# A change to a kernel

A Trainium2 kernel in raw Bass. Each change is traced through the code before it is run; then its result is given, and at the end why.

## The inputs

From the reference program:

~~~python
D_MODEL = 1024
BATCH = 1
SEQ = 1024
DEPTH = 1
GRID_W = 64
CTX_LEN = 256
HEAD_DIM = 64
A_HEADS = 8
A_KV_HEADS = 2
A_WINDOW = 128
A_BLOCK = 128
B_HEADS = 8
NA_MAX_KH = 8
NA_KW = 16
NA_ROW_BLOCK = 2
A_WIDTH = A_HEADS * HEAD_DIM
A_KV_WIDTH = A_KV_HEADS * HEAD_DIM
B_WIDTH = B_HEADS * HEAD_DIM
MIX_WIDTH = A_WIDTH + B_WIDTH
IN_COLS = A_WIDTH + 2 * A_KV_WIDTH + 3 * B_WIDTH
FFN_HIDDEN = -(-8 * D_MODEL // (3 * 256)) * 256
N_MOD = 6
ROPE_BASE = 10000.0
EPS = 1e-6
CHUNK = 64
D_MIX = D_MODEL
D_A = D_MIX // 2
D_B = D_MIX - D_A
A_HEADS_2 = 4
A_HEAD_DIM = D_A // A_HEADS_2
B_HEADS_2 = 4
B_DK = D_B // 2
B_DV = D_B
B_HEAD_K = B_DK // B_HEADS_2
B_HEAD_V = B_DV // B_HEADS_2
B_GATE_RANK = 16
B_GATE_TAU = 16.0
D_FF = 4 * D_MODEL
D_IN = 2 * D_A + 2 * B_DK + 2 * B_DV + B_GATE_RANK
_drawn_inputs = setup_inputs
def setup_inputs(seed=0):
    out = dict(first_inputs(seed))
    for name, value in second_inputs(seed + 1).items():
        if name != "x":
            out[name + "_2"] = value
    return out
def setup_inputs(seed=0):
    import zlib
    import numpy as np
    out = dict(_drawn_inputs(seed))
    spreads = {}
    factors = {'norm1_g': 4.218,
     'qn_a': 8.0,
     'kn_a': 8.0,
     'sink_a': 8.0,
     'qn_b': 8.0,
     'kn_b': 8.0,
     'rpb_b': 8.0,
     'on_a': 3.521,
     'on_b': 3.519,
     'norm2_g': 2.826,
     'gmlp_ln_g_2': 19.262,
     'gmlp_ln_b_2': 45.446,
     'gla_out_g_2': 10.122,
     'gmlp_bs_2': 8.0,
     'gmlp_out_g_2': 6.361,
     'post_mix_g_2': 2.957,
     'pre_ff_g_2': 2.773,
     'post_ff_g_2': 3.1}
    for name, (base, spread) in spreads.items():
        noise = np.random.default_rng([zlib.crc32(name.encode()), seed]).standard_normal(out[name].shape)
        drawn = base * np.exp(spread * noise) if base else spread * noise
        out[name] = __import__('jax').numpy.asarray(drawn.astype(out[name].dtype))
    for name, factor in factors.items():
        out[name] = (out[name] * factor).astype(out[name].dtype)
    return out
~~~

## The kernel

This version passes the check below. Parts that the changes do not touch are left out, as marked.

~~~python
from contextlib import ExitStack
import numpy as np
import concourse.bass as bass
from concourse import mybir
F32 = mybir.dt.float32
F32R = mybir.dt.float32r
ALU = mybir.AluOpType
ACT = mybir.ActivationFunctionType
AX_X = mybir.AxisListType.X
ds = bass.ds
P = 128
D = 1024
S = 1024
# ... lines 14 to 38 left out
def program(nc, t, out):
# ... lines 40 to 53 left out
    ident = fixed("ident", [P])
# ... lines 55 to 81 left out
    w_hi = at("w_hi", [2, 2048], F32R, ring + 8192)
    w_lo = at("w_lo", [2, 2048], F32R, ring + 8192 * 3)
# ... lines 84 to 130 left out
    with ctx:
        ps = ctx.enter_context(nc.psum_tensor("ps", [P, 8, 512], F32))
# ... lines 133 to 179 left out
        def load_weights(sp, p, source, dst=None):
# ... lines 181 to 219 left out
        def norm_tile(pool, j, before, width, groups=1):
            cols = slice(groups * j, groups * j + groups)
# ... lines 222 to 228 left out
            pool.tensor_tensor(rstd[:, cols], msq[:, cols], neg_half[:, cols], ALU.pow).then_inc(rs_done, 1)
        def sum_tile(act, j, before, source):
# ... lines 231 to 234 left out
            act.activation(junk[:, :], source, ACT.Square, accum_out=sumsq[:, j:j + 1]).then_inc(ss_done, 1)
# ... lines 236 to 246 left out
        def turn_tile(pe, j, b, before, bank0=4, step=2):
# ... lines 248 to 256 left out
        def turned_hi(act, j, b, before, bank0=4, at=0, step=2):
            act.wait_ge(tr_done, before + 1)
            act.wait_ge(tr_done, before + j + 1)
            act.activation(tile_cols(ht_hi, j + at), turned(b, bank0, step), ACT.Copy).then_inc(th_done, 1)
        def turned_lo(dve, j, b, before, bank0=4, at=0, step=2):
            dve.wait_ge(th_done, before + j + 1)
            dve.tensor_tensor(tile_cols(ht_lo, j + at), turned(b, bank0, step), tile_cols(ht_hi, j + at).bitcast(F32), ALU.subtract).then_inc(tl_done, 1)
        def norms_pool(pool, n, before, width, groups=1, shift=None, shifts=0):
# ... lines 265 to 275 left out
        def turn_act(act, n, before, used, at=0):
# ... lines 277 to 281 left out
        def turn_dve(dve, n, before, source, gain, shifted=False, at=0):
# ... lines 283 to 298 left out
        def split_hi(act, p, slot, used=None):
# ... lines 300 to 304 left out
            act.activation(w_hi[:, slot, :], staged(p)[:, :], ACT.Copy).then_inc(w_hi_done, 1)
        def split_lo(dve, p, slot):
            dve.wait_ge(w_hi_done, p + 1)
            dve.tensor_tensor(w_lo[:, slot, :], staged(p)[:, :], w_hi[:, slot, :].bitcast(F32), ALU.subtract).then_inc(w_lo_done, 1)
        def rows_pe(pe, p, slot, tiles, tiles_before, d0, lag=4, at=0, bank_of=None, weights=None):
# ... lines 310 to 312 left out
            for j in range(tiles):
# ... lines 314 to 316 left out
                bank = (bank_of or bank_of_row)(j)
# ... lines 318 to 344 left out
        def heads_act(act, panel, p_next, tiles, t0, d0, sq0):
# ... lines 346 to 348 left out
            for j, b in each_tile(act, tiles):
                act.wait_ge(dense_done, d0 + 1)
                act.wait_ge(dense_done, d0 + j + 1)
                bank = ps[:, b, 0:PN]
                if kind == "v":
                    act.activation(row_tile(v_nat, t0 + j, col, PN), bank, ACT.Copy).then_inc(dense_evac, 1)
# ... lines 355 to 378 left out
        def heads_dve(dve, panel, before, p_next, tiles, t0, d0, sq0, n, mods=None):
# ... lines 380 to 398 left out
        def pool_roots(pool, panel, tiles, n, sums):
            H = panel[2] // HD
# ... lines 401 to 407 left out
            half = neg_half[:, 0:tiles * H].rearrange("p (t h) -> p t h", h=H)
            pool.tensor_tensor(hrs[:, 0:tiles, 0:H], hms[:, 0:tiles, 0:H], half, ALU.pow).then_inc(hrs_done, 1)
        def pool_gains(pool, panel, tiles, t0, n):
            kind, col, width, gain, turn = panel
            H = width // HD
# ... lines 413 to 419 left out
            for g in range(0, tiles, 4):
# ... lines 421 to 425 left out
                part = rows[:, g:g + 4]
# ... lines 427 to 433 left out
                pool.tensor_tensor(part, part, bcast(rope[:, 0, g:g + 4, :], 2, H), ALU.mult).then_inc(roped, 1)
                pool.wait_ge(roped, pool_steps[0] + 5)
                pool.tensor_tensor(part, part, out4, ALU.add).then_inc(roped, 1)
# ... lines 437 to 477 left out
        def keys_act(act):
            act.wait_ge(*panel_used(P_O - 1))
            act_q(act, 0, 0, 0)
            for j in range(10):
                act.wait_ge(kt_tr, j + 1)
                act.activation(kt[:, :, 0, j * P:(j + 1) * P], turned_keys(j), ACT.Copy).then_inc(kt_hi, 1)
        def keys_dve(dve):
            dve_q(dve, 0, 0, 0)
            for j in range(10):
                dve.wait_ge(kt_hi, j + 1)
                dve.tensor_tensor(kt[:, :, 1, j * P:(j + 1) * P], turned_keys(j), kt[:, :, 0, j * P:(j + 1) * P].bitcast(F32),
                                  ALU.subtract).then_inc(kt_lo, 1)
# ... lines 490 to 568 left out
        def joined(ph, n):
# ... lines 570 to 647 left out
        def pe_turn_o(pe, ph, i, n):
            pe.wait_ge(ot_evac, unit(ph, i, n) + 1)
            pe.transpose(ps[:, 7, P:2 * P], o_t[:, :], ident[:, :]).then_inc(on_done, 1)
# ... lines 651 to 673 left out
        def act_q(act, ph, i, n):
# ... lines 675 to 678 left out
            act.activation(q_t[:, n // 4, 0, :], ps[:, 6, :], ACT.Copy).then_inc(qh_done, 1)
# ... lines 680 to 689 left out
        def turned_p(ph, n):
            cols = P * len(chunks(ph, n))
            return cols, ps[:, 4:6, :].rearrange("p a n -> p (a n)")[:, 0:cols]
        def act_p(act, ph, i, n):
# ... lines 694 to 697 left out
            cols, source = turned_p(ph, n)
            act.activation(prob_t[n % 2][:, 0, 0:cols], source, ACT.Copy).then_inc(pa_evac, 1)
        def act_o(act, ph, i, n):
# ... lines 701 to 704 left out
            act.activation(o_t[:, :], ps[:, 7, 0:P], ACT.Copy).then_inc(ot_evac, 1)
# ... lines 706 to 732 left out
        def dve_q(dve, ph, i, n):
            dve.wait_ge(qh_done, quad(ph, i, n) + 1)
            dve.tensor_tensor(q_t[:, n // 4, 1, :], ps[:, 6, :], q_t[:, n // 4, 0, :].bitcast(F32), ALU.subtract).then_inc(ql_done, 1)
        def dve_min(dve, ph, i, n, j):
# ... lines 737 to 747 left out
            if ph == B:
                dve.wait_ge(tab_done, 4 * (i + 1) if joined(ph, n) else 4 * i + 2)
# ... lines 750 to 767 left out
        def dve_p(dve, ph, i, n):
# ... lines 769 to 772 left out
            cols, source = turned_p(ph, n)
            dve.tensor_copy(prob_t[n % 2][:, 1, 0:cols], source).then_inc(pb_evac, 1)
# ... lines 775 to 917 left out
        def _(sp):
            sp.dma_start(cond[:, 0, :], t["c"][0].rearrange("(p k) -> p k", k=KT)).then_inc(cond_in, 16)
            sp.dma_start(cond[:, 1, :], t["c_ctx"].rearrange("(p k) -> p k", k=KT)).then_inc(cond_in, 16)
            sp.dma_start(ident[:, :], t["k_ident"]).then_inc(pe_consts_in, 16)
# ... lines 922 to 995 left out
        def _(act):
# ... lines 997 to 1006 left out
            for j in range(NT):
                act.wait_ge(dense_done, D_X + NT * 8 + j + 1)
                act.activation(v_nat[:, j, X_PANELS[8][1]:X_PANELS[8][1] + PN], ps[:, j % 4, 0:PN], ACT.Copy).then_inc(dense_evac, 1)
# ... lines 1010 to 1058 left out
        g1_in, mod2_in, norm2_in = sem("g1_in"), sem("mod2_in"), sem("norm2_in")
        merged, gain2_done, x1_stored = sem("merged"), sem("gain2_done"), sem("x1_stored")
        tmp = at("tmp", [2, PN], F32, k_off + 2048 * 22)
        x1_dram = nc.dram_tensor("x1_dram", [S, D], F32, kind="Internal").ap()
# ... lines 1063 to 1068 stand in the diff
        TAIL = 4
        class Seven:
            pass
        def seven(tag, n, kinds, w_up, w_down, rows_at, t_at, act_at, s_at, side_at, tiny_at, first=None):
# ... lines 1073 to 1076 left out
            if first is None:
                names = ("sq", "ms", "rs", "scaled", "rows", "mixed", "turned", "hi7", "lo7", "w_sum", "w_hi", "w_lo", "made", "kept",
                         "joined", "silu_done", "acted", "act_sum", "sum_stored", "t_sum", "a2_hi", "a2_lo", "w2_hi", "w2_lo",
                         "step_done", "bank_done", "y_copy", "y_add")
                (f.sq, f.ms, f.rs, f.scaled, f.rows, f.mixed, f.turned, f.hi7, f.lo7, f.w_sum, f.w_hi, f.w_lo, f.made, f.kept,
                 f.joined, f.silu_done, f.acted, f.act_sum, f.sum_stored, f.t_sum, f.a2_hi, f.a2_lo, f.w2_hi, f.w2_lo,
# ... lines 1083 to 1087 left out
                (f0.sq, f0.ms, f0.rs, f0.scaled, f0.rows, f0.mixed, f0.turned, f0.hi7, f0.lo7, f0.w_sum, f0.w_hi, f0.w_lo, f0.made, f0.kept,
                 f0.joined, f0.silu_done, f0.acted, f0.act_sum, f0.sum_stored, f0.t_sum, f0.a2_hi, f0.a2_lo, f0.w2_hi, f0.w2_lo,
                 f0.step_done, f0.bank_done, f0.y_copy, f0.y_add) = (0 for x in names)
                f0.w_in, f0.raw_stored, f0.a2_in, f0.w2_in = [0, 0], [0, 0], [0] * LOOK, [0] * LOOK
            else:
                (f.sq, f.ms, f.rs, f.scaled, f.rows, f.mixed, f.turned, f.hi7, f.lo7, f.w_sum, f.w_hi, f.w_lo, f.made, f.kept,
                 f.joined, f.silu_done, f.acted, f.act_sum, f.sum_stored, f.t_sum, f.a2_hi, f.a2_lo, f.w2_hi, f.w2_lo,
                 f.step_done, f.bank_done, f.y_copy, f.y_add) = (
                     first.sq, first.ms, first.rs, first.scaled, first.rows, first.mixed, first.turned, first.hi7, first.lo7, first.w_sum,
                     first.w_hi, first.w_lo, first.made, first.kept, first.joined, first.silu_done, first.acted, first.act_sum,
# ... lines 1098 to 1102 left out
                f0.mixed, f0.turned, f0.hi7, f0.lo7 = 16, 24, 24, 24
                f0.w_sum, f0.w_hi, f0.w_lo, f0.made, f0.kept, f0.joined = 4 * M, 7 * M, 7 * M, 7 * M, M, 7 * M
# ... lines 1105 to 1113 left out
            t_hi, t_lo = ([at(f"{tag}_t_{part}{i}", [4, 512], F32R, t_at[i] + off) for i in range(3)]
                          for part, off in (("hi", 0), ("lo", 8192)))
            stages = [at(f"{tag}_stage{i}", [KT, PN], F32, x) for i, x in enumerate((ring, xnr))]
            w7_hi = [at(f"{tag}_w7_hi{b}", [4, P], F32R, ring + 2048 * x) for b, x in enumerate((4, 6, 12, 14, 8, 10, 16))]
            w7_lo = [at(f"{tag}_w7_lo{b}", [4, P], F32R, ring + 2048 * x) for b, x in enumerate((5, 7, 13, 15, 9, 11, 17))]
# ... lines 1119 to 1125 left out
            def x_of(part, b, k):
                if b in (P1, P2):
                    return (ht_hi, ht_lo)[part][:, (4 if b == P2 else 0) + k, 0:512]
                if b in (P5, P3):
                    return (ht_hi, ht_lo)[part][:, (4 if b == P3 else 0) + k, 512:1024]
                return (t_hi, t_lo)[part][(P6, P7, P4).index(b)][:, k, :]
            def late_block(part, g, j):
                cols = slice(j * P, (j + 1) * P)
# ... lines 1134 to 1144 stand in the diff
            def square_row(act, j, source):
                if j:
                    act.wait_ge(f.sq, f0.sq + j)
                act.activation(junk[:, :], source, ACT.Square, accum_out=sq_sum[:, j:j + 1]).then_inc(f.sq, 1)
# ... lines 1149 to 1153 left out
            def turn_row(pe, j):
                pe.wait_ge(f.rows, f0.rows + j + 1)
                if j >= 2:
                    pe.wait_ge(f.lo7, f0.lo7 + j - 1)
                for k in range(KT):
                    mm = pe.transpose(ps[:, 4 + 2 * (j % 2) + k // 4, (k % 4) * P:(k % 4 + 1) * P],
                                      rows[:, j, k * P:(k + 1) * P], ident[:, :])
                mm.then_inc(f.turned, 1)
            def turn_block(pe, g, j):
                e = 4 * g + j
# ... lines 1164 to 1174 stand in the diff
                act.activation(tile_cols(ht_hi, j), turned(j % 2), ACT.Copy).then_inc(f.hi7, 1)
            def row_lo(dve, j):
                dve.wait_ge(f.hi7, f0.hi7 + j + 1)
                dve.tensor_tensor(tile_cols(ht_lo, j), turned(j % 2), tile_cols(ht_hi, j).bitcast(F32), ALU.subtract).then_inc(f.lo7, 1)
            def block_hi(act, g, j):
                act.wait_ge(f.turned, f0.turned + 4 + 4 * g + j + 1)
                act.activation(late_block(0, g, j), bank_late(4 * g + j), ACT.Copy).then_inc(f.hi7, 1)
            def block_lo(dve, g, j):
                dve.wait_ge(f.hi7, f0.hi7 + 4 + 4 * g + j + 1)
                dve.tensor_tensor(late_block(1, g, j), bank_late(4 * g + j), late_block(0, g, j).bitcast(F32), ALU.subtract).then_inc(f.lo7, 1)
            def mix_first(dve, j):
                a, c, d = half(j, 0), half(4 + j, 0), half(4 + j, 1)
                dve.wait_ge(f.turned, f0.turned + j + 1)
                dve.wait_ge(f.rows, f0.rows + 4 + j + 1)
                dve.tensor_tensor(a, c, a, ALU.subtract).then_inc(f.mixed, 1)
                dve.wait_ge(f.mixed, f0.mixed + 2 * j + 1)
                dve.tensor_tensor(c, d, c, ALU.subtract).then_inc(f.mixed, 1)
            def mix_second(dve, j):
                a, d = half(j, 0), half(4 + j, 1)
                dve.wait_ge(f.turned, f0.turned + 4 + j + 1)
                dve.wait_ge(f.mixed, f0.mixed + 2 * j + 2)
                dve.tensor_tensor(d, d, a, ALU.subtract).then_inc(f.mixed, 1)
            def mix_third(dve, j):
                b, d = half(j, 1), half(4 + j, 1)
                dve.wait_ge(f.mixed, f0.mixed + 8 + j + 1)
                dve.tensor_tensor(b, b, d, ALU.subtract).then_inc(f.mixed, 1)
            def slot(q):
                return stages[q % 2]
            def load(sp, q):
                c, kind = q // per, q % per
                if q >= 2:
                    sp.wait_ge(f.w_lo, f0.w_lo + 7 * (q - 1))
                sp.dma_start(slot(q)[:, :, :], panel_of(t[w_up[kind]], c * PN)).then_inc(f.w_in[q % 2], 16)
            def w_block(q, K, part):
                return slot(q)[:, 4 * K:4 * K + 4, part * P:(part + 1) * P]
            def w_source(q, b):
                return (w_block(q, 0, 0), w_block(q, 1, 0), w_s2[:, :, :], w_s1[:, :, :], w_block(q, 0, 1), w_block(q, 1, 0),
                        w_block(q, 1, 1))[b]
            def weight_hi(act, q, b):
                if b in (P6, P5, P7, P3):
                    act.wait_ge(f.w_sum, f0.w_sum + 4 * q + {P6: 2, P5: 1, P7: 3, P3: 4}[b])
# ... lines 1216 to 1232 stand in the diff
                    out, x, y, op = w_s2[:, :, :], w_s1[:, :, :], a11, ALU.subtract
                elif i == 2:
                    dve.wait_ge(f.w_sum, f0.w_sum + 4 * q + 1)
                    out, x, y, op = a21, a11, a21, ALU.subtract
                else:
                    dve.wait_ge(f.w_sum, f0.w_sum + 4 * q + 2)
                    dve.wait_ge(f.w_lo, f0.w_lo + 7 * q + 2)
# ... lines 1240 to 1268 stand in the diff
            def join(dve, q, i):
# ... lines 1270 to 1276 stand in the diff
                    if q == 0:
                        dve.wait_ge(f.turned, f0.turned + 24)
                    if gated and q % 2 == 0:
                        if c:
                            dve.wait_ge(f.acted, f0.acted + 4 * c)
                    elif c >= len(acts):
                        dve.wait_ge(f.raw_stored[c % len(acts)], f0.raw_stored[c % len(acts)] + 16 * (c // len(acts)))
                        dve.wait_ge(f.act_sum, f0.act_sum + 4 * (c - len(acts) + 1))
                else:
                    dve.wait_ge(f.joined, done + (0, 0, 2, 3, 4, 3, 5)[i])
                out, x, b = ((c11, c1[:, :], P2), (c21, c1[:, :], P6), (c12, c21, P5), (c21, c21, P7), (c22, c21, P5), (c12, c12, P3),
                             (c21, c21, P4))[i]
                dve.tensor_tensor(out, x, bank(q, b), ALU.add).then_inc(f.joined, 1)
            READY = (1, 5, 6, 7)
            def silu_of(act, c, i):
                part = parts(2 * c)[(0, 2, 3, 1)[i]]
                act.wait_ge(f.joined, f0.joined + 14 * c + READY[i])
                act.activation(part, part, ACT.Silu).then_inc(f.silu_done, 1)
            def square_of(act, c, i):
                part = parts(c)[(0, 2, 3, 1)[i]]
                act.wait_ge(f.joined, f0.joined + 7 * c + READY[i])
                act.activation(part, part, ACT.Relu).then_inc(f.silu_done, 1)
                act.wait_ge(f.silu_done, f0.silu_done + 4 * c + i + 1)
                act.activation(part, part, ACT.Square).then_inc(f.acted, 1)
            def gated_of(dve, c, i):
                place = (0, 2, 3, 1)[i]
                part = parts(2 * c + 1)[place]
                dve.wait_ge(f.joined, f0.joined + 14 * c + 7 + READY[i])
                dve.wait_ge(f.silu_done, f0.silu_done + 4 * c + i + 1)
                dve.tensor_tensor(part, gate[:, place, :], part, ALU.mult).then_inc(f.acted, 1)
            def sum_of(dve, c, i):
# ... lines 1308 to 1313 left out
                x, y, op = ((c12, c22, ALU.add), (sums[:, 0, :], c11, ALU.subtract), (c11, c12, ALU.subtract),
# ... lines 1315 to 1388 left out
            def step_sp(sp, s):
# ... lines 1390 to 1392 left out
                elif s < 4:
                    sp.wait_ge(f.w_lo, f0.w_lo + 7 * (Q - 1))
                else:
                    sp.wait_ge(f.w_lo, f0.w_lo + 7 * Q)
# ... lines 1397 to 1401 left out
                if i == 0:
                    sp.wait_ge(f.made, f0.made + 7 * (Q - 1) + (P5 if c < 8 else P3) + 1)
# ... lines 1404 to 1419 left out
            def step_act(act, s):
                i, c, r = s // n, s % n, s % 4
                act.wait_ge(f.a2_in[s % LOOK], f0.a2_in[s % LOOK] + 16 * (s // LOOK + 1))
                if s < 4:
                    act.wait_ge(f.made, f0.made + 7 * (Q - 1) + free_at[s])
                else:
                    act.wait_ge(*released(s - 4))
                act.activation(a_hi[r][:, :], a_raw[s % LOOK][:, :], ACT.Copy).then_inc(f.a2_hi, 1)
# ... lines 1428 to 1431 left out
                act.activation(b_hi[r][:, :], b_source(s)[:, :], ACT.Copy).then_inc(f.w2_hi, 1)
            def t_sum(dve, s):
                i, c = s // n, s % n
                if i in (1, 2, 4, 5):
# ... lines 1436 to 1441 left out
                    dve.tensor_tensor(dst[:, :], x[:, :], y[:, :], ALU.subtract).then_inc(f.t_sum, 1)
            def step_dve(dve, s):
# ... lines 1444 to 1447 left out
                dve.tensor_tensor(a_lo[r][:, :], a_raw[s % LOOK][:, :], a_hi[r][:, :].bitcast(F32), ALU.subtract).then_inc(f.a2_lo, 1)
                dve.wait_ge(f.w2_hi, f0.w2_hi + s + 1)
                dve.tensor_tensor(b_lo[r][:, :], b_source(s)[:, :], b_hi[r][:, :].bitcast(F32), ALU.subtract).then_inc(f.w2_lo, 1)
# ... lines 1451 to 1454 left out
            def tile_mm(pe, s, j, last):
                i, c, r = s // n, s % n, s % 4
                bank, cols = down_bank(i, j), slice(j * P, (j + 1) * P)
# ... lines 1458 to 1464 left out
            def step_pe(pe, s):
                i, c = s // n, s % n
                step_ready(pe, s)
                if s == 0:
                    pe.wait_ge(f.lo7, f0.lo7 + 24)
                if i == 1 and c == 0:
                    pe.wait_ge(f.joined, f0.joined + 7 * Q)
# ... lines 1472 to 1489 left out
            def copies_act(act, i):
# ... lines 1491 to 1494 left out
                for j in range(4):
                    act.wait_ge(f.bank_done, f0.bank_done + 4 * i + j + 1)
                    act.activation(y_part(j, 0) if i == 0 else y_part(4 + j, 1), down_bank(i, j), ACT.Copy).then_inc(f.y_copy, 1)
# ... lines 1498 to 1537 left out
            f.turn_row, f.turn_block, f.row_hi, f.row_lo, f.block_hi, f.block_lo = turn_row, turn_block, row_hi, row_lo, block_hi, block_lo
            f.mix_first, f.mix_second, f.mix_third = mix_first, mix_second, mix_third
            f.load, f.weight_hi, f.weight_lo, f.weight_sum, f.product = load, weight_hi, weight_lo, weight_sum, product
# ... lines 1541 to 1543 left out
        def blocks_pe(pe, f, evac):
            pe.wait_ge(dense_evac, evac - 3)
            f.product(pe, 0, P1)
            f.turn_block(pe, 0, 0)
            f.turn_block(pe, 0, 1)
            pe.wait_ge(dense_evac, evac - 2)
# ... lines 1550 to 1567 stand in the diff
        def blocks_act(act, f):
# ... lines 1569 to 1579 stand in the diff
                f.tick_act(act, 0, b)
            for q in range(1, f.Q):
# ... lines 1582 to 1598 stand in the diff
        f1 = seven("swiglu", CH1, "gu", ("w_gate", "w_up"), "w_down", k_off, (nat, nat + 16384, k_off + 32768),
# ... lines 1600 to 1606 stand in the diff
                f.weight_sum(dve, 0, i)
# ... lines 1608 to 1614 stand in the diff
        OUT_STAGE = [out_raw, stage, stage_x, stage, stage, stage_x]
        OUT_LANDED = {1: weights_landed(P_O + 1), 2: (w_landed_2, 64), 3: weights_landed(P_O + 3), 4: weights_landed(P_O + 4),
                      5: (w_landed_2, 80)}
        OUT_FREE = {3: D_O + 8, 4: D_O + 20, 5: D_O + 24}
        OUT_END = D_O + 32
        def out_w(x):
            return (out_hi0[:, :], out_lo0[:, :]) if x == 0 else (w_hi[:, x % 2, :], w_lo[:, x % 2, :])
# ... lines 1622 to 1624 left out
        def out_split_hi(act, x):
# ... lines 1626 to 1628 left out
            act.activation(out_w(x)[0], OUT_STAGE[x][:, :], ACT.Copy).then_inc(w_hi_done, 1)
        def out_split_lo(dve, x):
            dve.wait_ge(w_hi_done, P_O + x + 1)
            dve.tensor_tensor(out_w(x)[1], OUT_STAGE[x][:, :], out_w(x)[0].bitcast(F32), ALU.subtract).then_inc(w_lo_done, 1)
# ... lines 1633 to 1696 left out
        def merge_act(act):
# ... lines 1698 to 1716 left out
            row(0)
            out_split_hi(act, 4)
            row(1)
            row(2)
# ... lines 1721 to 1727 stand in the diff
            for j in range(5, NT):
                square(j)
            act.wait_ge(dense_done, OUT_END)
            act.wait_ge(x1_stored, 16 * NT)
            blocks_act(act, f1)
        def merge_dve(dve):
            def merge(h, i):
                x, first = OUT_PART[h]
                n, j = 4 * h + i, first + i
                cols = slice(OUT_COL[x] * PN, (OUT_COL[x] + 1) * PN)
# ... lines 1738 to 1742 left out
                dve.tensor_tensor(tmp[:, n % 2, :], out_bank(h, i), mod_2[:, 0, cols], ALU.mult).then_inc(dense_evac, 1)
# ... lines 1744 to 1746 left out
                dve.tensor_tensor(q_nat[:, j, cols], q_nat[:, j, cols], tmp[:, n % 2, :], ALU.add).then_inc(merged, 1)
# ... lines 1748 to 1809 left out
            merge(6, 3)
            merge(7, 0)
            f1.weight_lo(dve, 0, P1)
            f1.weight_lo(dve, 0, P2)
# ... lines 1814 to 1820 stand in the diff
            f1.mix_first(dve, 0)
            merge(7, 3)
# ... lines 1823 to 1830 stand in the diff
        gain_z = at("gain_z", [D], F32, k_off + 2048 * 18)
        x1_part = [at(f"x1_part{i}", [512], F32, x) for i, x in enumerate([rope_at, rope_at + 2048, hsq_at] + units(k_off, 15, 11, 12, 13, 14))]
        x1_in = [sem(f"x1_in{i}") for i in range(8)]
        g2_in, x2_step, x2_done, x2_last = sem("g2_in"), sem("x2_step"), sem("x2_done"), sem("x2_last")
# ... lines 1835 to 1879 left out
        def swiglu_act(act):
            def beside(act, s):
                if s == 3 * N1 + 4:
                    act.wait_ge(*weights_landed(P_Z))
                    act.activation(z0_hi[:, :], z0_raw[:, :], ACT.Copy).then_inc(w_hi_done, 1)
# ... lines 1885 to 1898 left out
        def swiglu_dve(dve):
            def finish(m):
                j, h, part = x2_part(m)
# ... lines 1902 to 1904 left out
                dve.tensor_tensor(part, part, g2[:, 512 * h:512 * (h + 1)], ALU.mult).then_inc(x2_step, 1)
                dve.wait_ge(x2_step, (m if m < 11 else m - 1 if m > 11 else 15) + 1)
                dve.wait_ge(x1_in[m % 8], 16 * (m // 8 + 1))
                dve.tensor_tensor(part, part, x1_part[m % 8][:, :], ALU.add).then_inc(x2_done, 1)
            def last(j):
                part, product = x2_part(8 + j)[2], x1_part[j]
                dve.wait_ge(f1.bank_done, 24 + j + 1)
                dve.wait_ge(x2_done, 16)
                dve.tensor_tensor(product[:, :], f1.down_bank(6, j), g2[:, 0:512], ALU.mult).then_inc(x2_last, 1)
                dve.wait_ge(x2_last, 2 * j + 1)
                dve.tensor_tensor(part, part, product[:, :], ALU.add).then_inc(x2_last, 1)
# ... lines 1916 to 1920 left out
            def beside(dve, s):
# ... lines 1922 to 1933 left out
                if s == 3 * N1 + 6:
                    dve.wait_ge(w_hi_done, P_Z + 1)
                    dve.tensor_tensor(z0_lo[:, :], z0_raw[:, :], z0_hi[:, :].bitcast(F32), ALU.subtract).then_inc(w_lo_done, 1)
# ... lines 1937 to 1951 left out
        RANK = 16
# ... lines 1953 to 1981 left out
        CH = 64
# ... lines 1983 to 2035 left out
        def project_pool(pool):
# ... lines 2037 to 2047 left out
            for g in range(8, 24):
# ... lines 2049 to 2052 left out
                j, half = g % 8, slice(PN * (g // 8 - 1), PN * (g // 8))
                pool.wait_ge(dense_evac, D_Z + NT * 7 + g + 1)
                pool.tensor_tensor(zg[:, j, half], zg[:, j, half], mix_gain[:, 1, half], ALU.mult).then_inc(zg_done, 1)
# ... lines 2056 to 2061 left out
        def low_rank_pe(pe):
            pe.wait_ge(lr_split, 2)
            pe.wait_ge(dense_evac, D_Z + NT)
            for h in range(2):
                bank = ps[0:RANK, 4 + h, :]
# ... lines 2067 to 2074 left out
        def turn_ws(pe):
# ... lines 2076 to 2080 left out
            pe.transpose(ps[:, 5, 0:GH], bs_nat[0:GH, :], ident[0:GH, 0:GH]).then_inc(wst_done, 1)
# ... lines 2082 to 2153 left out
        def mixed_values(pe, j):
# ... lines 2155 to 2161 left out
            for a in range(2):
# ... lines 2163 to 2165 left out
                for c in range(2):
                    for b in range(2):
                        rows, cols = slice(CH * b, CH * b + CH), slice(CH * c, CH * c + CH)
# ... lines 2169 to 2202 left out
        def low_rank_act(act):
            act.wait_ge(lr_ones, 1)
            for h in range(2):
                act.wait_ge(lr_done, h + 1)
                act.activation(lr_t[0:RANK, h * 512:(h + 1) * 512], ps[0:RANK, 4 + h, :], ACT.Copy).then_inc(lr_evac, 1)
# ... lines 2208 to 2227 left out
        def turned_qk(act, j):
# ... lines 2229 to 2233 left out
            act.activation(qk_t[:, j % 2, :, :].rearrange("p q n -> p (q n)"), ps[:, 2, :], ACT.Copy).then_inc(tq_evac, 1)
# ... lines 2235 to 2255 left out
        def evict_z(act, p, j):
# ... lines 2257 to 2259 left out
            bank = upper_bank(j) if p == 0 else lower_pair(j) if p >= 7 else bank_of_row(j)
            act.activation(dst[:, j, col:col + PN], bank, fn, **more).then_inc(dense_evac, 1)
        def project_act(act):
            for p in range(10):
                if p == 1:
                    act.wait_ge(lr_in, 16)
                    act.activation(w_lr_hi[:, :, :], w_lr[:, :, :], ACT.Copy).then_inc(lr_split, 1)
# ... lines 2267 to 2271 left out
                for j in range(4 if p == 0 else 0, NT):
# ... lines 2273 to 2279 left out
                    if (p, j) == (3, 3):
                        act.wait_ge(wst_done, 1)
                        act.activation(ws_t[:, :, :].rearrange("p h n -> p (h n)"), ps[:, 4, :], ACT.Copy).then_inc(wst_evac, 1)
                        act.activation(bs_t[:, :], ps[:, 5, 0:GH], ACT.Copy).then_inc(wst_evac, 1)
# ... lines 2284 to 2302 left out
        def gates_dve(dve):
            for g in range(4):
                dve.wait_ge(la_step, 8 + g + 1)
                dve.scalar_tensor_tensor(out=two(la, g), in0=ps[:, 4 + g, :], scalar=0.0, in1=two(la, g),
                                         op0=ALU.min, op1=ALU.subtract).then_inc(la_done, 1)
# ... lines 2308 to 2362 left out
        def project_dve(dve):
            split_z(dve, 1)
            dve.wait_ge(lr_split, 1)
            dve.tensor_tensor(w_lr_lo[:, :, :], w_lr[:, :, :], w_lr_hi[:, :, :].bitcast(F32), ALU.subtract).then_inc(lr_split, 1)
# ... lines 2367 to 2465 left out
        def leave_act(act):
            for j in range(2):
                turned_hi(act, j, j, T_M)
            for p in range(4):
# ... lines 2470 to 2473 left out
                for j in range(NT + (2 if p == 3 else 0)):
                    if j < NT:
# ... lines 2476 to 2486 left out
                        act.activation(q_nat[:, j, p * PN:(p + 1) * PN], ps[:, j % 4, 0:PN], ACT.Copy).then_inc(dense_evac, 1)
# ... lines 2488 to 2501 left out
        def leave_dve(dve):
            for j in range(NT):
# ... lines 2504 to 2506 left out
                dve.tensor_tensor(ht_lo[:, :, j * P:(j + 1) * P], turned(j % 2),
                                  ht_hi[:, :, j * P:(j + 1) * P].bitcast(F32), ALU.subtract).then_inc(tl_done, 1)
# ... lines 2509 to 2525 left out
            for j in range(1, NT + 3):
                if j <= NT:
                    add(j - 1)
                if j >= 3:
# ... lines 2530 to 2536 stand in the diff
        x3 = at("x3", [NT, D], F32, k_off)
        ge_in, e_scaled, e_done, out_stored = sem("ge_in"), sem("e_scaled"), sem("e_done"), sem("out_stored")
        e_sq, e_ms, e_rs, e_last = sem("e_sq"), sem("e_ms"), sem("e_rs"), sem("e_last")
        e_sum, e_part, e_mean, e_root = (
# ... lines 2541 to 2570 left out
        def ffn_act(act):
            def square(count, source, total):
                if count:
                    act.wait_ge(e_sq, count)
                act.activation(junk[:, 0:source.shape[1]], source, ACT.Square, accum_out=total).then_inc(e_sq, 1)
# ... lines 2576 to 2588 left out
        def ffn_dve(dve):
# ... lines 2590 to 2596 left out
            def last(j):
                part = f2.y[:, 4 + j, 0:512]
                dve.wait_ge(f2.bank_done, f2.before.bank_done + 24 + j + 1)
                dve.wait_ge(f2.y_add, f2.before.y_add + 24)
                dve.tensor_tensor(part, part, f2.down_bank(6, j), ALU.add).then_inc(e_last, 1)
# ... lines 2602 to 2650 left out
    P=128
# ... lines 2652 to 2658 left out
    for half,pos in enumerate((tok//64,tok%64)):
# ... lines 2660 to 2693 left out
~~~

## The check

Each version is built for the chip and then run in the instruction-level simulator with its race detector on. The run must end, and the outputs must be finite and agree with the reference within bounds. A version can fail by a data race, a semaphore race, a deadlock, NaN or inf, wrong values, a read of memory that it has not written, or a refusal by the build. The simulator fills memory that was never written with NaN and refuses most reads of bytes that still belong to an earlier tile. The race detector takes semaphore waits and drains, with what follows from them, as order. Queue order serves between TensorE's matmuls and transposes, except in the row-tile case below; on another engine it does not order a compute instruction's write after an earlier compute instruction's read, whatever the distance. It also counts as data races, when nothing orders them, two engines on one PSUM bank and 32-partition quadrant, reads included; two matmuls from different row tiles of one tiling mode into one bank and quadrant; and two Pool instructions in which different Q7 cores both read or both write the same 16 partitions, the cores being counted from each operand's start partition. A wait on an engine's compute instruction covers its earlier compute instructions. Most reads of SBUF or PSUM bytes last written under another tensor's name are refused, padding included.

## Change 1, to the kernel above

~~~diff
--- before.py
+++ after.py
@@ -1063,6 +1063,7 @@
         def units(base, *ns):
             return [base + 2048 * n for n in ns]
         P1, P2, P6, P5, P7, P3, P4 = range(7)
+        FIRST = (P1, P2, P3, P5, P7, P6, P4)
         DOWN = ("P1", "P5", "P6", "P3", "P7", "P2", "P4")
         DOWN_ACT = (0, 3, 4, 6, 5, 1, 2)
         LOOK = 5
@@ -1134,11 +1135,17 @@
                 high = slice(512 + j * P, 512 + (j + 1) * P)
                 if g == 0:
                     return (ht_hi, ht_lo)[part][:, 4:8, high]
-                if g == 2:
+                if g == 1:
                     return (ht_hi, ht_lo)[part][:, 0:4, high]
-                return (t_hi, t_lo)[part][(1, 3, 4).index(g)][:, :, cols]
+                return (t_hi, t_lo)[part][(3, 2, 4).index(g)][:, :, cols]
+            def late_at(e):
+                return 4 + (e % 4 if e < 12 else (e - 12) % 3)
             def bank_late(e):
-                return ps[:, 4 + e % 4, :].rearrange("p (k n) -> p k n", n=P)
+                return ps[:, late_at(e), :].rearrange("p (k n) -> p k n", n=P)
+            def place_of(q, b):
+                return 7 * q + (FIRST.index(b) if q == 0 else b)
+            def w_at(q, b):
+                return {P6: P3, P3: P6}.get(b, b) if q == 0 else b
             def half(j, k):
                 return rows[:, j, 512 * k:512 * (k + 1)]
             f.row = lambda j: rows[:, j, :]
@@ -1164,11 +1171,12 @@
                 if g == 0:
                     pe.wait_ge(f.rows, f0.rows + 4 + j + 1)
                 else:
-                    pe.wait_ge(f.mixed, f0.mixed + (8 + j + 1, 2 * j + 1, 2 * j + 2, 12 + j + 1)[g - 1])
-                pe.wait_ge(f.lo7, f0.lo7 + (3 + j // 2 if g == 0 else e + 1))
-                source = (half(4 + j, 1), half(4 + j, 1), half(j, 0), half(4 + j, 0), half(j, 1))[g]
+                    pe.wait_ge(f.mixed, f0.mixed + (2 * j + 1, 2 * j + 2, 8 + j + 1, 12 + j + 1)[g - 1])
+                held = [x for x in range(e) if late_at(x) == late_at(e)]
+                pe.wait_ge(f.lo7, f0.lo7 + (3 + j // 2 if g == 0 else 4 + held[-1] + 1))
+                source = (half(4 + j, 1), half(j, 0), half(4 + j, 0), half(4 + j, 1), half(j, 1))[g]
                 for k in range(4):
-                    mm = pe.transpose(ps[:, 4 + e % 4, k * P:(k + 1) * P], source[:, k * P:(k + 1) * P], ident[:, :])
+                    mm = pe.transpose(ps[:, late_at(e), k * P:(k + 1) * P], source[:, k * P:(k + 1) * P], ident[:, :])
                 mm.then_inc(f.turned, 1)
             def row_hi(act, j):
                 act.wait_ge(f.turned, f0.turned + j + 1)
@@ -1216,17 +1224,17 @@
                 else:
                     act.wait_ge(f.w_in[q % 2], f0.w_in[q % 2] + 16 * (q // 2 + 1))
                 if q:
-                    act.wait_ge(f.made, f0.made + 7 * (q - 1) + b + 1)
-                act.activation(w7_hi[b][:, :, :], w_source(q, b), ACT.Copy).then_inc(f.w_hi, 1)
+                    act.wait_ge(f.made, f0.made + place_of(q - 1, {P6: P3, P3: P6}.get(b, b) if q == 1 else b) + 1)
+                act.activation(w7_hi[w_at(q, b)][:, :, :], w_source(q, b), ACT.Copy).then_inc(f.w_hi, 1)
             def weight_lo(dve, q, b):
-                dve.wait_ge(f.w_hi, f0.w_hi + 7 * q + b + 1)
-                dve.tensor_tensor(w7_lo[b][:, :, :], w_source(q, b), w7_hi[b][:, :, :].bitcast(F32), ALU.subtract).then_inc(f.w_lo, 1)
+                dve.wait_ge(f.w_hi, f0.w_hi + place_of(q, b) + 1)
+                dve.tensor_tensor(w7_lo[w_at(q, b)][:, :, :], w_source(q, b), w7_hi[w_at(q, b)][:, :, :].bitcast(F32), ALU.subtract).then_inc(f.w_lo, 1)
             def weight_sum(dve, q, i):
                 a11, a12, a21, a22 = w_block(q, 0, 0), w_block(q, 1, 0), w_block(q, 0, 1), w_block(q, 1, 1)
                 if i == 0:
                     dve.wait_ge(f.w_in[q % 2], f0.w_in[q % 2] + 16 * (q // 2 + 1))
                     if q:
-                        dve.wait_ge(f.w_lo, f0.w_lo + 7 * (q - 1) + 4)
+                        dve.wait_ge(f.w_lo, f0.w_lo + 7 * (q - 1) + (6 if q == 1 else 4))
                     out, x, y, op = w_s1[:, :, :], a21, a22, ALU.add
                 elif i == 1:
                     dve.wait_ge(f.w_sum, f0.w_sum + 4 * q + 1)
@@ -1240,29 +1248,35 @@
                     out, x, y, op = a12, a12, w_s2[:, :, :], ALU.subtract
                 dve.tensor_tensor(out, x, y, op).then_inc(f.w_sum, 1)
             def bank(q, b):
+                if q == 0:
+                    return ps[:, (0, 1, 7, 3, 0, 2, 4)[b], :]
                 return ps[:, (7 * q + b) % 4, :]
             JOINED = {P2: 1, P6: 2, P5: 5, P7: 4, P3: 6, P4: 7}
             def product(pe, q, b):
-                pe.wait_ge(f.w_lo, f0.w_lo + 7 * q + b + 1)
+                pe.wait_ge(f.w_lo, f0.w_lo + place_of(q, b) + 1)
                 if q == 0:
-                    pe.wait_ge(f.lo7, f0.lo7 + {P1: 4, P2: 4, P6: 12, P5: 16, P7: 20, P3: 8, P4: 24}[b])
-                if 7 * q + b >= 4:
+                    pe.wait_ge(f.lo7, f0.lo7 + {P1: 4, P2: 4, P3: 8, P5: 12, P7: 16, P6: 20, P4: 24}[b])
+                    if b == P7:
+                        pe.wait_ge(f.kept, f0.kept + 1)
+                elif q == 1 and b < 4:
+                    pe.wait_ge(f.joined, f0.joined + JOINED[(P5, P7, P2, P3)[b]])
+                else:
                     before, held = (7 * q + b - 4) // 7, (7 * q + b - 4) % 7
                     if held == P1:
                         pe.wait_ge(f.kept, f0.kept + before + 1)
                     else:
                         pe.wait_ge(f.joined, f0.joined + 7 * before + JOINED[held])
                 for k in range(4):
-                    pe.matmul(bank(q, b), w7_hi[b][:, k, :], x_of(0, b, k), start=(k == 0), stop=False)
-                    pe.matmul(bank(q, b), w7_hi[b][:, k, :], x_of(1, b, k), start=False, stop=False)
-                    mm = pe.matmul(bank(q, b), w7_lo[b][:, k, :], x_of(0, b, k), start=False, stop=(k == 3))
+                    pe.matmul(bank(q, b), w7_hi[w_at(q, b)][:, k, :], x_of(0, b, k), start=(k == 0), stop=False)
+                    pe.matmul(bank(q, b), w7_hi[w_at(q, b)][:, k, :], x_of(1, b, k), start=False, stop=False)
+                    mm = pe.matmul(bank(q, b), w7_lo[w_at(q, b)][:, k, :], x_of(0, b, k), start=False, stop=(k == 3))
                 mm.then_inc(f.made, 1)
             def parts(q):
                 c = q // per
                 c11, c21, c22, c12 = (((gate if gated and q % 2 == 0 else acts[c % len(acts)]))[:, x, :] for x in range(4))
                 return c11, c21, c22, c12
             def keep(act, q):
-                act.wait_ge(f.made, f0.made + 7 * q + P1 + 1)
+                act.wait_ge(f.made, f0.made + place_of(q, P1) + 1)
                 if q:
                     act.wait_ge(f.joined, f0.joined + 7 * (q - 1) + 2)
                 act.activation(c1[:, :], bank(q, P1), ACT.Copy).then_inc(f.kept, 1)
@@ -1270,7 +1284,7 @@
                 c11, c21, c22, c12 = parts(q)
                 done = f0.joined + 7 * q
                 made = (P2, P6, P5, P7, P7, P3, P4)[i]
-                dve.wait_ge(f.made, f0.made + 7 * q + made + 1)
+                dve.wait_ge(f.made, f0.made + place_of(q, made) + 1)
                 if i == 0:
                     c = q // per
                     dve.wait_ge(f.kept, f0.kept + q + 1)
@@ -1550,18 +1564,25 @@
             f.product(pe, 0, P2)
             f.turn_block(pe, 0, 2)
             f.turn_block(pe, 0, 3)
-            for g in (1, 2):
-                for j in range(4):
-                    f.turn_block(pe, g, j)
+            for j in range(3):
+                f.turn_block(pe, 1, j)
             pe.wait_ge(dense_evac, evac)
+            f.product(pe, 0, P3)
+            f.turn_block(pe, 1, 3)
+            for j in range(3):
+                f.turn_block(pe, 2, j)
+            f.product(pe, 0, P5)
+            f.turn_block(pe, 2, 3)
+            for j in range(3):
+                f.turn_block(pe, 3, j)
+            f.product(pe, 0, P7)
+            f.turn_block(pe, 3, 3)
+            f.turn_block(pe, 4, 0)
+            f.turn_block(pe, 4, 1)
             f.product(pe, 0, P6)
-            for j in range(4):
-                f.turn_block(pe, 3, j)
-            f.product(pe, 0, P5)
-            for j in range(4):
-                f.turn_block(pe, 4, j)
-            for b in (P7, P3, P4):
-                f.product(pe, 0, b)
+            f.turn_block(pe, 4, 2)
+            f.turn_block(pe, 4, 3)
+            f.product(pe, 0, P4)
             for q in range(1, f.Q):
                 for b in range(7):
                     f.product(pe, q, b)
@@ -1569,11 +1590,14 @@
             for g in range(2):
                 for j in range(4):
                     f.block_hi(act, g, j)
-            for b in (P7, P3, P4):
-                f.weight_hi(act, 0, b)
+            f.weight_hi(act, 0, P7)
             f.tick_act(act, 0, P1)
+            for j in range(4):
+                f.block_hi(act, 2, j)
+            f.weight_hi(act, 0, P6)
+            f.weight_hi(act, 0, P4)
             f.tick_act(act, 0, P2)
-            for g in (2, 3, 4):
+            for g in (3, 4):
                 for j in range(4):
                     f.block_hi(act, g, j)
             for b in (P6, P5, P7, P3, P4):
@@ -1582,17 +1606,33 @@
                 for b in range(7):
                     f.tick_act(act, q, b)
         def blocks_dve(dve, f):
+            f.mix_first(dve, 2)
             for j in range(4):
-                f.mix_second(dve, j)
                 f.block_lo(dve, 0, j)
+            f.mix_first(dve, 3)
             for j in range(4):
-                f.mix_third(dve, j)
                 f.block_lo(dve, 1, j)
-            for b in (P7, P3, P4):
-                f.weight_lo(dve, 0, b)
-            for g in (2, 3, 4):
-                for j in range(4):
-                    f.block_lo(dve, g, j)
+            f.weight_lo(dve, 0, P7)
+            for j in range(4):
+                f.block_lo(dve, 2, j)
+            f.mix_second(dve, 0)
+            f.mix_second(dve, 1)
+            f.block_lo(dve, 3, 0)
+            f.mix_second(dve, 2)
+            f.block_lo(dve, 3, 1)
+            f.mix_second(dve, 3)
+            f.block_lo(dve, 3, 2)
+            f.weight_lo(dve, 0, P6)
+            f.mix_third(dve, 0)
+            f.block_lo(dve, 3, 3)
+            f.mix_third(dve, 1)
+            f.block_lo(dve, 4, 0)
+            f.mix_third(dve, 2)
+            f.block_lo(dve, 4, 1)
+            f.mix_third(dve, 3)
+            f.weight_lo(dve, 0, P4)
+            f.block_lo(dve, 4, 2)
+            f.block_lo(dve, 4, 3)
             for q in range(f.Q):
                 for b in range(7):
                     f.tick_dve(dve, q, b)
@@ -1600,7 +1640,7 @@
                    (k_off + 8192, k_off), k_off + 16384, units(ht, 14, 24, 26, 28, 30), head_gain_at)
         def first_weights_act(act, f, before, behind):
             act.wait_ge(dense_done, before)
-            for b in (P1, P2, P6, P5):
+            for b in (P1, P2, P3, P5):
                 f.weight_hi(act, 0, b)
         def first_weights_dve(dve, f):
             for i in range(3):
@@ -1608,7 +1648,7 @@
             f.weight_lo(dve, 0, P1)
             f.weight_lo(dve, 0, P2)
             f.weight_sum(dve, 0, 3)
-            f.weight_lo(dve, 0, P6)
+            f.weight_lo(dve, 0, P3)
             f.weight_lo(dve, 0, P5)
         OUT_COL = [0, 1, 2, 3, 1, 0]
         OUT_PART = [(0, 0), (1, 0), (2, 0), (3, 0), (2, 4), (3, 4), (4, 4), (5, 4)]
@@ -1721,7 +1761,7 @@
             out_split_hi(act, 5)
             row(3)
             act.wait_ge(dense_done, D_O + 28)
-            for b in (P1, P2, P6, P5):
+            for b in (P1, P2, P3, P5):
                 f1.weight_hi(act, 0, b)
                 if b == P2:
                     square(4)
@@ -1814,7 +1854,7 @@
             merge(7, 1)
             modulate(4)
             f1.weight_sum(dve, 0, 3)
-            f1.weight_lo(dve, 0, P6)
+            f1.weight_lo(dve, 0, P3)
             f1.weight_lo(dve, 0, P5)
             merge(7, 2)
             modulate(5)
@@ -1823,8 +1863,6 @@
             modulate(6)
             f1.mix_first(dve, 1)
             modulate(7)
-            f1.mix_first(dve, 2)
-            f1.mix_first(dve, 3)
             blocks_dve(dve, f1)
         x2_dram = nc.dram_tensor("x2_dram", [S, D], F32, kind="Internal").ap()
         g2 = at("g2", [D], F32, k_off + 2048 * 16)
@@ -2530,7 +2568,7 @@
                     scale(j - 3)
                 if LAG_M <= j < LAG_M + 4:
                     f2.row_lo(dve, j - LAG_M)
-                if j >= 7:
+                if j in (7, 8):
                     f2.mix_first(dve, j - 7)
             blocks_dve(dve, f2)
         gain_e = at("gain_e", [D], F32, rope_at)
~~~

### Trace

1. The diff in order.
   - `FIRST` gives the new order of chunk 0's products: P1, P2, P3, P5, P7, P6, P4. The indices are P1=0, P2=1, P6=2, P5=3, P7=4, P3=5, P4=6.
   - `late_block`, `late_at` and `bank_late` remap the transposed groups. Banks are 4+e%4 for e<12, then 4..6 cyclically.
   - `place_of` and `w_at` renumber the semaphore places of q=0 and swap the P3 and P6 weight slots.
   - `turn_block` gets new sources and new waits on `mixed` and `lo7`.
   - `weight_hi`, `weight_lo` and `weight_sum` use the new places and slots.
   - `bank`, `product`, `keep` and `join` give q=0 the banks P1 0, P2 1, P3 2, P5 3, P7 0, P6 7, P4 4.
   - `blocks_pe`, `blocks_act` and `blocks_dve` are reordered.
   - The first weights become P1, P2, P3, P5. `mix_first` 2 and 3 move into `blocks_dve` for both f1 and f2.

2. Does each group land where its product reads?
   - g0 is `half(4+j,1)` unmixed, into ht rows 4:8 high, which `x_of` gives P3.
   - g1 is `half(j,0)` after mixed 2j+1, into ht 0:4 high, for P5.
   - g2 is `half(4+j,0)` after 2j+2. `(3,2,4).index(2)` is 1, so t[1], for P7.
   - g3 is `half(4+j,1)` after 8+j+1, into t[0], for P6. g4 is `half(j,1)` after 12+j+1, into t[2], for P4.
   - These are the old pairs of source and destination, only renumbered. The `lo7` thresholds 8, 12, 16, 20, 24 for P3, P5, P7, P6, P4 equal 4+4(g+1).

3. Mixing order. DVE increments `mixed` through `mix_first` 0..3 (1..8), `mix_second` 0..3 (9..12) and `mix_third` 0..3 (13..16), in that order. `mix_first` 0 and 1 precede `blocks_dve`; for f2, `j in (7, 8)` gives 0 and 1. `mix_second(j)` overwrites d behind `turned` 4+j+1, the g0 transpose that reads d. `mix_third(j)` writes `half(j,1)`, whose earlier reader `turn_row` finished before `mix_first(j)`. No transpose source is overwritten early.

4. Transposing banks. For e=0..3 the `lo7` waits 3, 3, 4, 4 clear rows 2 and 3 from banks 4..7.
   - e=4 holds e=0: lo7 5. e=11 holds e=7: lo7 12.
   - e=12, bank 4, holds e=8: 13. e=14, bank 6, holds e=10: 15.
   - e=15, bank 4, holds e=12: 17. e=16, bank 5, holds e=13: 18. e=18, bank 4, holds e=15: 20. e=19, bank 5, holds e=16: 21.
   
   `block_lo` waits on `hi7`, so ACT's read of the bank is covered too. The Trainium skill's PSUM page makes simultaneous access to one bank and quadrant an error, even at different columns, so whole-bank hand-over is what counts, and these waits give it.

5. Product banks of q=0. Banks 0 and 1 follow evac-3 and evac-2; banks 2 and 3 follow `pe.wait_ge(dense_evac, evac)`. P7 reuses bank 0 behind `kept` 1. P6 in bank 7 needs e=11 released (lo7 16) and waits for 20. P4 in bank 4 needs e=18 released (lo7 23) and waits for 24.

6. Next chunk. For q=1, b=0..3 the banks are 3, 0, 1, 2, last held by P5, P7, P2, P3. The tuple `(P5, P7, P2, P3)[b]` waits on joined 5, 4, 1, 6. `join` reads P5 last at i=4, P7 at i=3, P2 at i=0 and P3 at i=5, so each matches. For b=4, held is P1 with before=1: bank 3 behind kept 2. If the down steps use banks 4 and 7, are those still held? Product (1, P4) waited for joined 9, past all seven joins of q=0, earlier on the PE queue.

7. Weight slots. For q=0, P3 takes slot 2 and P6 slot 5. At q=1, writing slot 2 waits for made place 2+1=3 (P3), and slot 5 for 5+1=6 (P6). P5, P7 and P4 wait for 4, 5, 7. `weight_sum(1,0)` waits for w_lo 6, which covers P5's read of `w_s1` and P6's of `w_s2`. `weight_sum(0,3)` overwrites a12 behind w_lo 2, which covers P2. Hi order P1, P2, P3, P5, P7, P6, P4 equals lo order.

8. Does ACT's early `weight_hi(0, P3)`, now needing w_sum 4, block? In f1, DVE issues `weight_sum(dve, 0, 3)` after `modulate(4)`. ACT's `square(4)` stands right after P2, before P3, so row 4's sum is issued. In f2, sum 3 needs w_lo 2, hence w_hi 2, both already issued. No cycle there.

9. The body of `tick_act` is left out. Could `tick_act(act, 0, P1)`, now before `weight_hi` P6 and P4, itself raise `w_hi` for q=1 and satisfy `weight_lo(0, P6)`'s wait of 6 early? On DVE, `weight_lo(dve, 0, P6)` follows `block_lo(3, 0)`, whose hi7 17 comes from ACT's `block_hi(3, 0)`, issued after `weight_hi` P6, P4 and tick P2. A wait on an engine's compute instruction covers its earlier compute instructions, so P6 and P4 are finished even in that case. P7's threshold of 5 precedes tick P1. The count is safe either way.

10. Walk for a deadlock.
   - PE g1 j=2 needs mixed 5, from `mix_first(2)`, the first item in `blocks_dve`. P3 needs lo7 8 and w_lo 3. e=7 needs mixed 7, from `mix_first(3)`, after `block_lo(0,3)`.
   - P5 needs w_lo 4 and lo7 12; `block_lo(1,3)` supplies the latter. e=12..14 need mixed 9..11. DVE issues `mix_second` 0 and 1 before waiting for e=12, 2 before e=13, 3 before e=14.
   - P7 needs w_lo 5, lo7 16 and kept 1; `weight_lo` P7 precedes `block_lo(2,0)`. e=15 needs mixed 12, already issued. DVE's `block_lo(3,3)` waits only behind these.
   - e=16 and e=17 need mixed 13 and 14, issued before `block_lo(4,0)`. P6 needs w_lo 6, issued before `mix_third(0)`, and lo7 20.
   - e=18 and e=19 need mixed 15 and 16; both are issued before `block_lo(4,2)`. P4's w_lo 7 is issued before it too.
   
   ACT's order of blocks matches `turned`, so the chain runs through.

11. Earlier writes to memory. `block_hi(1)` now writes ht high 0:4. Its `turned` wait follows every earlier PE dense matmul, and ACT in f1 has waited for `OUT_END`. `block_hi(2)` writes t[1] (nat+16384) sooner than before. It waits on e=8, which waits for lo7 9, after DVE's `modulate(7)`; `x1_stored` is waited for as well. `w_s2` must now live until `weight_lo` P6. Its address is in left-out lines; no printed write in between names it.

12. Joins. For q=0 they wait for made 2, 6, 4, 5, 5, 3, 7, the places of P2, P6, P5, P7, P7, P3, P4; `keep` waits for 1. The down steps' made waits use Q-1, which keeps the old order.

13. Weighing. No printed line yields a fault. The riskiest new access is product P6 in transposing bank 7, closed by `P6: 20` in the lo7 wait against the 16 required. Next is the `w_hi` count around tick P1, closed by hi7 17 ahead of `weight_lo` P6. The residual risk is the unseen placement of `w_s2`. The forecast is that the version passes.

Verdict before the run: it passes the check (chance of passing: 80 in 100).

### Result

The version passed the check.

## Why change 1 passed

A near version failed with a data race:

~~~text
RaceCondition: Single-core race (core 0)
WRITE(swiglu_w7_hi5_8615) without proper synchronization with prior op READ(w_hi_70) which is PE instruction #5705, but this WRITE is only synchronized with PE instructions through #5666.
Prior Instruction I-11147 :  PE Matmult out=[dt.float32@ps_set+1536:[[4096, 128], [1, 256]]] in=[dt.float32r@w_hi_70_set+3072:[[4096, 128], [1, 256]], dt.float32r@ht_lo_73_set+4992:[[8192, 128], [1, 128]]] start_tensor_calc=False stop_tensor_calc=False tile_size=(128, 128) tile_position=(0, 0) 
[cut]
~~~

From that version to this one:

~~~diff
--- before.py
+++ after.py
@@ -1145,4 +1145,6 @@
             def place_of(q, b):
                 return 7 * q + (FIRST.index(b) if q == 0 else b)
+            def w_at(q, b):
+                return {P6: P3, P3: P6}.get(b, b) if q == 0 else b
             def half(j, k):
                 return rows[:, j, 512 * k:512 * (k + 1)]
@@ -1223,9 +1225,9 @@
                     act.wait_ge(f.w_in[q % 2], f0.w_in[q % 2] + 16 * (q // 2 + 1))
                 if q:
-                    act.wait_ge(f.made, f0.made + place_of(q - 1, b) + 1)
-                act.activation(w7_hi[b][:, :, :], w_source(q, b), ACT.Copy).then_inc(f.w_hi, 1)
+                    act.wait_ge(f.made, f0.made + place_of(q - 1, {P6: P3, P3: P6}.get(b, b) if q == 1 else b) + 1)
+                act.activation(w7_hi[w_at(q, b)][:, :, :], w_source(q, b), ACT.Copy).then_inc(f.w_hi, 1)
             def weight_lo(dve, q, b):
                 dve.wait_ge(f.w_hi, f0.w_hi + place_of(q, b) + 1)
-                dve.tensor_tensor(w7_lo[b][:, :, :], w_source(q, b), w7_hi[b][:, :, :].bitcast(F32), ALU.subtract).then_inc(f.w_lo, 1)
+                dve.tensor_tensor(w7_lo[w_at(q, b)][:, :, :], w_source(q, b), w7_hi[w_at(q, b)][:, :, :].bitcast(F32), ALU.subtract).then_inc(f.w_lo, 1)
             def weight_sum(dve, q, i):
                 a11, a12, a21, a22 = w_block(q, 0, 0), w_block(q, 1, 0), w_block(q, 0, 1), w_block(q, 1, 1)
@@ -1266,7 +1268,7 @@
                         pe.wait_ge(f.joined, f0.joined + 7 * before + JOINED[held])
                 for k in range(4):
-                    pe.matmul(bank(q, b), w7_hi[b][:, k, :], x_of(0, b, k), start=(k == 0), stop=False)
-                    pe.matmul(bank(q, b), w7_hi[b][:, k, :], x_of(1, b, k), start=False, stop=False)
-                    mm = pe.matmul(bank(q, b), w7_lo[b][:, k, :], x_of(0, b, k), start=False, stop=(k == 3))
+                    pe.matmul(bank(q, b), w7_hi[w_at(q, b)][:, k, :], x_of(0, b, k), start=(k == 0), stop=False)
+                    pe.matmul(bank(q, b), w7_hi[w_at(q, b)][:, k, :], x_of(1, b, k), start=False, stop=False)
+                    mm = pe.matmul(bank(q, b), w7_lo[w_at(q, b)][:, k, :], x_of(0, b, k), start=False, stop=(k == 3))
                 mm.then_inc(f.made, 1)
             def parts(q):
~~~

The easiest break is writing P3's chunk-0 weights early. After `act.wait_ge(dense_done, D_O + 28)`, ACT now splits P3 where it once split P6, while the output projection can still have rows to go (`OUT_END = D_O + 32`).

The weight slots lie over that projection's weights. `w_hi` starts at `ring + 8192` and fills 2048-byte units 4 to 11; `w_lo` fills 12 to 19. For `x` above 0, `out_w(x)` uses half `x % 2`. Panel `x` = 5, the last group in `OUT_PART`, reads units 8–11 and 16–19. P3's own slots are units 10 and 11; P6's are 12 and 13, in the half of panel `x` = 4, whose rows end at `D_O + 28`.

The near version wrote `w7_hi[b]` with b=5. The message names that pair: `swiglu_w7_hi5` against a matmul reading `w_hi` at +3072. Taken as elements, that is 12288 bytes, unit 10. PE was synchronized only through #5666, not #5705.

Here `w_at` sends P3 to slot 2. P6 takes slot 5 in `blocks_act`, after `act.wait_ge(dense_done, OUT_END)`. `weight_lo` and `product` follow `w_at`, and chunk 1 waits for the product that actually used each slot. The deciding rule, from the message: an overwrite needs synchronization with the earlier PE read.

On a chip. No chip run of this version is shown, and a pass in the simulator leaves that open.

The trace in hindsight. Step 7 came nearest: it found P3 in slot 2 and P6 in slot 5, and correctly matched chunk 1's waits, made 3 and 6. It never asked what those bytes held before, although the addresses of `w_hi`, `w_lo` and `w7_hi` are printed. Step 11 reviewed earlier writes to ht and t[1] and left out the early weight write. Step 13 ranked product P6 in bank 7 as riskiest; its wait, 20 against 16, does recount, but the near version's race was elsewhere.

Steps 9 and 11 touched left-out lines: the body of `tick_act`, which step 9 closed either way, and the address of `w_s2`. The pass settles the `w_s2` doubt for the checker.

To carry over. When a reorder makes a different item the early one, compute the byte range of its buffer against the tensors laid over it, and check that the wait ahead of the early write covers their last reader.
